# A change to a kernel

A Trainium2 kernel in raw Bass. Each change is traced through the code before it is run; then its result is given, and at the end why.

## The inputs

From the reference program:

~~~python
D_MODEL = 1024
BATCH = 1
SEQ = 256
DEPTH = 2
GRID_W = 64
CTX_LEN = 256
HEAD_DIM = 64
BLOCK = 128
WINDOW = 128
ROPE_BASE = 10000.0
NORM_EPS = 1e-6
NEG_INF = -1e30
N_BRANCH = 4
BRANCH_WIDTH = 256
RW_HEADS = 4
RW_WIDTH = RW_HEADS * HEAD_DIM
RW_DECAY_LORA = 64
RW_AAA_LORA = 64
RW_MV_LORA = 32
RW_GATE_LORA = 128
RW_GN_EPS = 64e-5
SW_HEADS = 4
SW_KV_HEADS = 2
MLA_HEADS = 4
MLA_NOPE = 64
MLA_ROPE = 32
MLA_V = 64
MLA_Q_RANK = 256
MLA_KV_RANK = 128
GA_HEADS = 4
GA_KV_HEADS = 2
D_FF = 3584
N_EXPERTS = 8
TOP_K = 2
D_FF_EXPERT = 3584
MOE_BLOCK = 128
IN_WIDTHS = (4 * RW_WIDTH,
             SW_HEADS * HEAD_DIM, SW_KV_HEADS * HEAD_DIM, SW_KV_HEADS * HEAD_DIM,
             MLA_Q_RANK, MLA_KV_RANK, MLA_ROPE,
             GA_HEADS * HEAD_DIM, GA_KV_HEADS * HEAD_DIM, GA_KV_HEADS * HEAD_DIM,
             N_BRANCH * D_MODEL)
kernel_name = 'hybrid_flow_backbone'
~~~

The reference program's inputs, by name, type and shape:

~~~text
x: float32 [1, 256, 1024]
c: float32 [1, 1024]
ctx: float32 [1, 256, 1024]
c_ctx: float32 [1024]
w_mod: float32 [2, 1024, 6144]
b_mod: float32 [2, 6144]
norm1: float32 [2, 1024]
norm2: float32 [2, 1024]
w_in: float32 [2, 1024, 6560]
w_branch: float32 [2, 4, 256, 1024]
w_out: float32 [2, 1024, 1024]
rw_mu: float32 [2, 2, 1024]
rw_w0: float32 [2, 2, 256]
rw_w1: float32 [2, 2, 256, 64]
rw_w2: float32 [2, 2, 64, 256]
rw_a0: float32 [2, 2, 256]
rw_a1: float32 [2, 2, 256, 64]
rw_a2: float32 [2, 2, 64, 256]
rw_v0: float32 [1, 256]
rw_v1: float32 [1, 256, 32]
rw_v2: float32 [1, 32, 256]
rw_g1: float32 [2, 256, 128]
rw_g2: float32 [2, 128, 256]
rw_k_k: float32 [2, 256]
rw_k_a: float32 [2, 256]
rw_r_k: float32 [2, 256]
rw_ln_w: float32 [2, 256]
rw_ln_b: float32 [2, 256]
sw_sink: float32 [2, 4]
mla_q_norm: float32 [2, 256]
mla_w_uq: float32 [2, 256, 384]
mla_kv_norm: float32 [2, 128]
mla_w_ukv: float32 [2, 128, 512]
ga_q_norm: float32 [2, 64]
ga_k_norm: float32 [2, 64]
ffn_w1: float32 [1, 1024, 3584]
ffn_w3: float32 [1, 1024, 3584]
ffn_w2: float32 [1, 3584, 1024]
moe_router: float32 [1, 1024, 8]
moe_w1: float32 [1, 8, 1024, 3584]
moe_w3: float32 [1, 8, 1024, 3584]
moe_w2: float32 [1, 8, 3584, 1024]
final_norm: float32 [1024]
~~~

## The kernel

This version passes the check below. Parts that the changes do not touch are left out, as marked.

~~~python
import numpy as np
import concourse.bass as bass
from concourse import mybir
from contextlib import ExitStack
P = 128
D = 1024
KD = D // P
CTX = 256
LAT = 256
TOK = CTX + LAT
DEPTH = 2
UW = 2048
UC = UW // KD
RING = 4
# ... lines 15 to 27 left out
MOD_UNITS = 6 * D // UC
# ... lines 29 to 34 left out
for _name, _w in (("c", 8), ("cc", 8), ("b_mod", 96), ("norm1", 16), ("norm2", 16), ("final", 8), ("mu", 32),
                  ("w0", 8), ("a0", 8), ("v0", 2), ("k_k", 4), ("k_a", 4), ("r_k", 4), ("ln_w", 4), ("ln_b", 4),
                  ("mla_q", 4), ("mla_kv", 2), ("ga_q", 2), ("ga_k", 2), ("sink", 8), ("eps", 1), ("eps_kk", 1),
# ... lines 38 to 47 left out
NSM = _n
CN = {}
# ... lines 50 to 54 left out
    CN[_name] = _n
    _n += _w
NCN = _n
FIRST_CN = CN["ident"]
PROJ_UNITS, MERGE_UNITS, OUT_UNITS = 10, 20, 4
# ... lines 60 to 66 stand in the diff
NORM_MOD_TILES = ((0, 4, 16), (30, 34))
# ... lines 68 to 77 stand in the diff
                    for at, mods, rest in zip(ATTENTION_IN, ATTENTION_MODS,
                                              (MERGE_UNITS + OUT_UNITS + FFN_IN_UNITS + FFN_OUT_UNITS,
                                               MERGE_UNITS + OUT_UNITS)))
assert LAYER_UNITS[1][-1] == DENSE_UNITS - 1
HALVES = [(u, b) for units in LAYER_UNITS for u in units for b in range(2)]
LAYER_END = (2 * len(LAYER_UNITS[0]), len(HALVES))
LAYER_START = (0, LAYER_END[0])
ATT_AT, GATE_AT = 8, 2 * PROJ_UNITS
OUT_AT = GATE_AT + 2 * MERGE_UNITS
# ... lines 87 to 93 stand in the diff
KK_, G_, KS_, TMP_ = 0, 2, 4, 6
TH_, AH_, GH_, VH_ = 16, 17, 18, 19
LW_, Q_, A_, KDIR_ = 20, 22, 24, 26
HATS_ = 28
Y_, VT_ = 18, 14
# ... lines 99 to 105 left out
ROWS = 43
LOGIT_ROWS = ROWS
MT, SG, MTMP = 20, 30, 38
NSQ, NR = {"n1": 16, "n2": 30, "final": 30}, {"n1": 24, "n2": 38, "final": 38}
IN_ORDER = (6, 7, 2, 3, 4, 5, 0, 1)
# ... lines 111 to 116 left out
        rows, cols = key
        return self.ap[rows, cols.start - CTX:cols.stop - CTX]
class Book:
    def __init__(self, known):
        self.known, self.marks, self.count, self.known_next = known, {}, {}, {}
    def tick(self, sem, *step):
        self.count[sem.name] = self.count.get(sem.name, 0) + 1
        self.marks[step] = (sem.name, self.count[sem.name])
        return sem, 1
    def same(self, step, other):
        self.marks[other] = self.marks[step]
    def again(self, sem):
        self.count[sem.name] = 0
    def reached(self, sem):
        return self.count.get(sem.name, 0)
def backbone(nc, wstream, small, vecs, consts, router, xin, out, known):
# ... lines 133 to 135 left out
    with ctx:
        def sb(name, shape, dt=F32):
            return ctx.enter_context(nc.sbuf_tensor(name, shape, dt))
        def sem(name):
            return ctx.enter_context(nc.semaphore(name))
        ring = sb("ring", [P, RING, UW])
        high_at = nc.sbuf_base
        ring_at = high_at - 4 * RING * UW
        sb("weights_high_room", [P, 4, HALF])
        xT = sb("xT", [P, KD, TOK])
        hT_at = nc.sbuf_base
        hT = sb("hT", [P, KD, TOK])
# ... lines 148 to 150 left out
        sm = sb("sm", [P, NSM])
        vec = sb("vec", [P, NVEC])
        cn = sb("cn", [P, NCN])
        csil = sb("csil", [P, KD, 32])
        modT = sb("modT", [P, DEPTH, 48, 2])
# ... lines 156 to 166 left out
        nm = sb("nm", [P, 4])
        dn = sb("dn", [P, 4])
        es = sb("es", [P, 4])
        rs = sb("rs", [P, 4])
        bank = [ctx.enter_context(nc.psum_tensor(f"bank{i}", [P, TOK], F32)) for i in range(8)]
        unit_loaded = [sem(f"unit_loaded{i}") for i in range(RING)]
        moe_loaded = [sem(f"moe_loaded{i}") for i in range(MOE_RING)]
        unit_used = sem("unit_used")
# ... lines 175 to 180 stand in the diff
        pooled = sem("pooled")
        tick = book.tick
        by_name = {s.name: s for s in (unit_used, products, vectors, scalars, pooled)}
        def done(*step):
            name, value = book.known.get(step, ("products", 1))
            return by_name[name], value
        def T(i, n=1):
            return arena[:, i, :] if n == 1 else arena[:, i:i + n, :]
        def V(name, i=0, n=1):
            return vec[:, VEC[name] + i:VEC[name] + i + n]
        def C(name, n=128, at=0):
            return cn[:, CN[name] + at:CN[name] + at + n]
        def S(name, at=0, n=128):
            return sm[:, SM[name] + at:SM[name] + at + n]
# ... lines 195 to 256 left out
        router_w = sb("router_w", [P, KD, 32])
# ... lines 258 to 272 left out
        wh = part("weights_high", [P, 4, HALF], high_at)
        ring_low = part("weights_low", [P, RING, UW], ring_at)
        more = T(25, 12).rearrange("p a b -> p (a b)").rearrange("p (s w) -> p s w", s=MOE_RING - RING)
        more_low = part("more_weights_low", [P, MOE_RING - RING, UW], tile_at(25))
        def split_tiles(name, i, n=KD):
            return part(name, [P, n, TOK], tile_at(i))
        h_low = part("h_low", [P, KD, TOK], hT_at)
        h_parts = {"rwkv": (split_tiles("h_high_rwkv", 28), split_tiles("h_low_rwkv", 36)),
                   "attention": (split_tiles("h_high_attention", 28), split_tiles("h_low_attention", 36)),
                   "gates": (split_tiles("h_high_gates", 8), h_low),
                   "ffn": (split_tiles("h_high_ffn", 30), h_low)}
        y_high = (split_tiles("y_high0", 16, 4), split_tiles("y_high1", 40, 4))
        y_low = split_tiles("y_low", 0)
        m_high, m_low = split_tiles("m_high", 8), split_tiles("m_low", MT)
# ... lines 287 to 292 stand in the diff
            s = q % MOE_RING
            return (ring[:, s, :], ring_low[:, s, :]) if s < RING else (more[:, s - RING, :], more_low[:, s - RING, :])
        more_high = part("more_weights_high", [P, UW], tile_at(37))
        def moe_high(q):
            a = q % AHEAD
# ... lines 298 to 307 left out
        ys = part("y_rows_high", [P, D], tile_at(21))
        yl = part("y_rows_low", [P, D], tile_at(41))
# ... lines 310 to 312 left out
        e_products, e_scalars, e_vectors = sem("e_products"), sem("e_scalars"), sem("e_vectors")
        moe_used = sem("moe_used")
# ... lines 315 to 317 left out
        def in_pass(i, *step):
            name, value = book.known.get(step, ("e_products", 1))
            s = by_name[name]
            return s, (i + 1) * per_pass(s) + value
        block = ctx.enter_context(nc.Block())
# ... lines 323 to 331 stand in the diff
            norm_mods_at = {LAYER_UNITS[0][OUT_AT // 2] + RING: (0, done("branch product", 0, 31)),
                            LAYER_UNITS[0][DOWN_AT // 2] + RING: (1, done("w3", 0, FT - 1))}
            for u in range(RING, DENSE_UNITS):
                if u in norm_mods_at:
                    part_, room_free = norm_mods_at[u]
                    sp.wait_ge(*room_free)
                    for i, t in enumerate(NORM_MOD_TILES[part_]):
                        sp.dma_start(norm_mod_room(t), wstream[NORM_MOD_AT + part_ * len(NORM_MODS[0]) + i])\
                            .then_inc(norm_mods_loaded, 16)
                sp.wait_ge(unit_used, u - RING + 1)
# ... lines 342 to 347 stand in the diff
                else:
                    sp.wait_ge(*done("root", ("n2", 1)))
                sp.dma_start(moe_slot(s)[0], wstream[DENSE_UNITS + s]).then_inc(moe_loaded[s], 16)
            with sp.Fori(1, EXPERTS * MOE_UNITS // MOE_RING) as i:
                for s in range(MOE_RING):
                    sp.wait_ge(moe_used, MOE_RING * i + (MOE_UNITS + s - MOE_RING + 1))
                    sp.dma_start(moe_slot(s)[0], wstream[MOE_RING * i + (DENSE_UNITS + s)]).then_inc(moe_loaded[s], 16)
            sp.wait_ge(*done("over"))
            again = sp.value_load(over_i[0:1, 0:1], min_val=0, max_val=3)
            def load(first, j, q):
                s = q % MOE_RING
                sp.wait_ge(moe_used, j * MOE_UNITS + ((EXPERTS + 1) * MOE_UNITS + q - MOE_RING + 1))
                sp.dma_start(moe_slot(s)[0], wstream[first + q]).then_inc(moe_loaded[s], 16)
            def first_unit(j):
                e = sp.value_load(over_i[0:1, bass.ds(j + 1, 1)], min_val=0, max_val=EXPERTS - 1)
                return sp.snap(e * MOE_UNITS + DENSE_UNITS)
# ... lines 364 to 366 left out
            with sp.If(again > 0):
                with sp.Fori(0, again) as j:
# ... lines 369 to 374 left out
            for k in (0, KD // 2):
                sp.wait_ge(*done("final", k + KD // 2 - 1))
                sp.dma_start(out[:, k:k + KD // 2, :], hT[:, k:k + KD // 2, CTX:TOK]).then_inc(out_stored, 16)
            sp.wait_ge(out_stored, 32)
        @block.tensor
        def _(pe):
# ... lines 381 to 387 left out
            def next_half():
# ... lines 389 to 392 left out
                return j, wh[:, j % 4, :], ring_low[:, u % RING, cols]
# ... lines 394 to 397 left out
            def project(o, w, stage, l, cols, width=P):
                high, low = h_parts[stage]
                for k in range(KD):
                    pe.wait_ge(*done("h low", stage, l, k))
# ... lines 402 to 404 left out
            def mod_row(l, m, b):
                u = MOD_AT[l, m]
                pe.wait_ge(unit_loaded[u % RING], 16 * (u // RING + 1))
                mod_row_of(ring[:, u % RING, :], b).then_inc(*tick(unit_used, "mod row product", l, m))
            def norm_mod_row(part_, i):
                (l, m), b = NORM_MODS[part_][i], norm_mods(part_)[1][i]
                pe.wait_ge(norm_mods_loaded, 16 * (len(NORM_MODS[0]) * (1 + part_) - part_))
                mod_row_of(norm_mod_room(NORM_MOD_TILES[part_][i]), b).then_inc(*tick(products, "mod row product", l, m))
            def norm_mod_turns(part_):
                for i, (l, m) in norm_mods(part_)[0]:
                    mod_turn(l, m, i, norm_mods(part_)[1][i])
            def mod_row_of(w, b):
                for k in range(KD):
                    for c in range(2):
                        g = 2 * (k % 2) + c
                        at = k * UC + c * P
                        ins = mm(bank[b][32 * g:32 * g + 32, 0:P], csil[:, k, :], w[:, at:at + P], k < 2, k >= KD - 2)
                return ins
            def mod_turn(l, m, half, b):
# ... lines 424 to 442 stand in the diff
                    ins = mm(bank[b][:, cols], C("ones"), T(NSQ[tag[0]] + k)[:, cols], k == 0, k == KD - 1)
                if KD - 1 in some:
                    ins.then_inc(*tick(products, "mean square", tag))
            def mean_square_of_sum(tag, cols, b):
                pe.wait_ge(*done("square added", tag, KD - 2))
                mm(bank[b][:, cols], C("ones"), T(NSQ[tag[0]])[:, cols], True, False)
# ... lines 449 to 455 stand in the diff
                    pe.wait_ge(*done("h low", stage, l, k))
                    at = slice(k * P, (k + 1) * P)
                    for b, (j, *w) in enumerate(halves):
# ... lines 459 to 470 stand in the diff
                        half_done(project(bank[i % 4][:], w, "rwkv", l, slice(0, TOK)), j, "f product", l, t)
                    if i == 2:
                        inner(l)
                    if i == 3:
                        direction(l, 0)
# ... lines 476 to 482 left out
            def inner(l):
                pe.wait_ge(small_loaded, 16 * (l + 1))
                pe.wait_ge(const_loaded, 32)
                for k in range(2):
                    pe.wait_ge(*done("shift", l, 6 + k))
                for n, name in enumerate(("w1", "a1", "g1") + (("v1",) if l else ())):
# ... lines 489 to 502 left out
            def second_decays(l):
                half_rows = slice(HD, 2 * HD)
                for j in range(2):
                    pe.wait_ge(*done("f0", l, IN_ORDER[4 + j]))
# ... lines 507 to 514 left out
            def kk_sums(l):
                for j in range(2):
                    pe.wait_ge(*done("decay", l, 0, j))
                    pe.wait_ge(*done("kk square", l, j))
# ... lines 519 to 675 left out
            def solve(l, n):
# ... lines 677 to 684 left out
                pe.wait_ge(*done("masked D", l, n))
# ... lines 686 to 690 left out
                else:
                    second_rates(l)
                    for i in (6, 7):
                        pe.wait_ge(*done("f0", l, IN_ORDER[i]))
# ... lines 695 to 761 left out
            def attention_in(l):
# ... lines 763 to 772 left out
                def head_var(j):
                    pe.wait_ge(*done("y square", l, j))
# ... lines 775 to 781 left out
                def norm_sum(n):
                    name, tiles, width = norm_jobs[n]
                    cols = slice(key_only(l, name), TOK)
                    pe.wait_ge(*(done("y root", l, n) if n < 2 else done("k taken", l, n - 2)))
                    for i in range(len(tiles)):
                        pe.wait_ge(*done("prep square", l, n, i))
# ... lines 788 to 790 left out
                def q_up(h):
                    pe.wait_ge(*(done("branch a", l, h) if h < 2 else done("prep root", l, h - 2)))
# ... lines 793 to 807 left out
                def rotate(n):
# ... lines 809 to 817 left out
                    else:
                        pe.wait_ge(*(done("prep root", l, n + 1) if n else done("k taken", l, 3)))
# ... lines 820 to 823 left out
                both = []
# ... lines 825 to 880 left out
            def attention(l):
# ... lines 882 to 937 left out
                for n in range(steps_of(l)):
                    if n < len(pairs):
                        scores(n)
                    for i, m in enumerate(mods_at(l, n)):
                        if m:
                            pe.wait_ge(*done("mod", *mods[m - 1]))
# ... lines 944 to 959 left out
            def merge(l):
                cols = slice(lo(l), TOK)
                last = len(pairs_of(l)) - 1
                for cp in range(4):
# ... lines 964 to 967 left out
                    both = [next_half() for _ in range(2)]
# ... lines 969 to 1009 left out
            def dense_ffn(l):
                pe.wait_ge(*done("mod", *NORM_MODS[0][-1]))
# ... lines 1012 to 1049 left out
            pe.wait_ge(const_loaded, 16)
# ... lines 1051 to 1066 left out
            pe.wait_ge(router_loaded, 16)
# ... lines 1068 to 1197 left out
        def _(act):
            act.dma_start(cn[:, 0:FIRST_CN], consts[:, 0:FIRST_CN]).then_inc(const_loaded, 16)
            def f(o, i, func, **kw):
                return nc.scalar.activation(o, i, func, **kw)
            def own():
                act.wait_ge(scalars, book.reached(scalars))
            def root(o, i, scale, eps, *step):
                f(o, i, ACT.Sqrt, scale=scale, bias=eps).then_inc(*tick(scalars, *step))
            def square(tag, k, cols):
                f(T(NSQ[tag[0]] + k)[:, cols], xT[:, k, cols], ACT.Square).then_inc(*tick(scalars, "square", tag, k))
            def rms_root(tag, cols, b):
                act.wait_ge(*done("mean square", tag))
                root(T(NR[tag[0]])[:, cols], bank[b][:, cols], 1.0 / D, V("eps"), "root", tag)
# ... lines 1211 to 1222 left out
            def h_high(stage, l, k, cols):
                high, _ = h_parts[stage]
                f(high[:, k, cols], hT[:, k, cols], ACT.Copy).then_inc(*tick(scalars, "h high", stage, l, k))
            def modulate(l, which, cols_of, stage=None, some=range(KD)):
                for k in some:
                    act.wait_ge(*done("x scaled", (f"n{which}", l), k))
                    act.wait_ge(*done("gains", l, which - 1, k // 2))
                    act.wait_ge(*done("mod", l, EARLY_MODS // 2 + k // 2 if which == 1 else MOD_UNITS - 1))
                    for n, (cols, s) in enumerate(cols_of):
                        ins = f(hT[:, k, cols], hT[:, k, cols], ACT.Identity, scale=gain[:, l, which - 1, k, s:s + 1],
                                bias=modT[:, l, (which - 1) * 24 + k, s:s + 1])
                    ins.then_inc(*tick(scalars, "h", l, which, k))
                    if stage and k > some[0] + 1:
                        act.wait_ge(*done("h", l, which, k - 1))
                        h_high(stage, l, k - 1, slice(0, TOK))
                    if stage and k == some[0]:
                        act.wait_ge(*done("h", l, which, k))
                        h_high(stage, l, k, slice(0, TOK))
                if stage:
                    act.wait_ge(*done("h", l, which, some[-1]))
                    h_high(stage, l, some[-1], slice(0, TOK))
            split = [0]
            def weights_high(upto):
                while split[0] < upto:
                    j = split[0]
                    split[0] += 1
                    u, cols = half_at(j)
                    act.wait_ge(unit_loaded[u % RING], 16 * (u // RING + 1))
                    if j >= 4:
                        act.wait_ge(*done("used", j - 4))
                    f(wh[:, j % 4, :], ring[:, u % RING, cols], ACT.Copy).then_inc(*tick(scalars, "weights high", j))
            act.wait_ge(vec_loaded, 16)
            f(csil[:, :, 0:2], V("c", 0, 16).rearrange("p (s k) -> p k s", s=2), ACT.Silu).then_inc(*tick(scalars, "silu c"))
            def mod_row(l, m, half, b):
                act.wait_ge(*done("mod row product", l, m))
                f(T(ROWS)[:, half * P:(half + 1) * P], bank[b][:, 0:P], ACT.Copy).then_inc(*tick(scalars, "mod row", l, m))
            def mod_bias(l, m, b):
                act.wait_ge(*done("mod product", l, m))
                for c in range(2):
                    ins = f(modT[:, l, 2 * m + c, :], bank[b][:, UC + 2 * c:UC + 2 * c + 2], ACT.Identity,
                            bias=V("b_mod", 48 * l + 2 * m + c))
                ins.then_inc(*tick(scalars, "mod", l, m))
            def take_norm_mods(part_):
                for i, (l, m) in norm_mods(part_)[0]:
                    mod_row(l, m, i, norm_mods(part_)[1][i])
# ... lines 1268 to 1292 stand in the diff
            for l in range(DEPTH):
                at, end = LAYER_START[l], LAYER_END[l]
                if l == 1:
                    squares(("n1", l), slice(0, TOK), (0, 2), 0, at, KD - 1)
                    take_norm_mods(1)
                    modulate(l, 1, both, "rwkv")
                weights_high(at + 4)
                act.wait_ge(*done("shift weights", l))
                def inner():
                    for n, (name, func, dst) in enumerate((("w1", ACT.Tanh, TH_), ("a1", ACT.Copy, AH_),
# ... lines 1303 to 1306 left out
                def decays(d):
                    for j in range(2):
                        act.wait_ge(*done("decay product", l, d, j))
                        f(X(d, LW_, j), bank[j if d else 4 + j][:], ACT.Sigmoid, bias=V("w0", l * 4 + d * 2 + j))\
                            .then_inc(*tick(scalars, "decay", l, d, j))
                def rates(d):
                    for j in range(2):
                        act.wait_ge(*done("rate product", l, d, j))
                        f(X(d, A_, j), bank[6 + j][:], ACT.Sigmoid, bias=V("a0", l * 4 + d * 2 + j))\
# ... lines 1316 to 1339 left out
                def gates_up():
# ... lines 1341 to 1343 left out
                    if l:
                        for j, tile in enumerate((GH_, VH_)):
                            act.wait_ge(*done("v product", l, j))
                            f(T(tile), bank[4 + j][:], ACT.Sigmoid, bias=V("v0", j)).then_inc(*tick(scalars, "v gate", l, j))
                for i, t in enumerate(IN_ORDER):
                    act.wait_ge(*done("f product", l, t))
                    if i in RAW_BEFORE:
                        act.wait_ge(*done("shift", l, IN_ORDER[RAW_BEFORE[i]]))
# ... lines 1352 to 1442 left out
                for j in range(2):
                    act.wait_ge(*done("y centred", l, j))
                    f(T(TMP_ + j)[:, cols], T(Y_ + j)[:, cols], ACT.Square).then_inc(*tick(scalars, "y square", l, j))
# ... lines 1446 to 1449 left out
                for j in range(2):
                    act.wait_ge(*done("y scaled", l, j))
                    f(T(Y_ + j)[:, cols], T(Y_ + j)[:, cols], ACT.Identity, scale=V("ln_w", 2 * l + j),
                      bias=V("ln_b", 2 * l + j)).then_inc(*tick(scalars, "y affine", l, j))
# ... lines 1454 to 1461 left out
                def norm_squares(n):
# ... lines 1463 to 1465 left out
                    for i, t in enumerate(tiles):
                        f(T(SQ[n] + i)[:, ncols], T(t)[:, ncols], ACT.Square).then_inc(*tick(scalars, "prep square", l, n, i))
# ... lines 1468 to 1533 left out
                def row_of(m):
                    if m >= 2:
                        act.wait_ge(*done("mod product", *mods[m - 2]))
# ... lines 1537 to 1574 left out
                if l == 0:
                    act.dma_start(sm[:], small[1]).then_inc(small_loaded, 16)
# ... lines 1577 to 1610 left out
            def expert_pass(i):
# ... lines 1612 to 1627 left out
                for p in range(PAIRS):
# ... lines 1629 to 1631 left out
                    f(gact[:, p % 2, :], bank[3 + p % 2][:, 0:UC], ACT.Silu).then_inc(*tick(e_scalars, "silu", p))
# ... lines 1633 to 1673 left out
        def _(dve):
# ... lines 1675 to 1677 left out
            def step(ins, *name):
                ins.then_inc(*tick(vectors, *name))
            fresh = [0]
            def chain(ins):
                fresh[0] += 1
                ins.then_inc(*tick(vectors, "chain", fresh[0]))
                own()
            def gains(l, which, pair=None):
                first, count = (0, KD) if pair is None else (2 * pair, 2)
                dve.wait_ge(*done("mod", l, (MOD_UNITS - 1 if which else EARLY_MODS - 1) if pair is None else
                                  EARLY_MODS // 2 + pair))
                sc = modT[:, l, 24 * which + 8 + first:24 * which + 8 + first + count, :]
                g = V(("norm1", "norm2")[which], KD * l + first, count).unsqueeze(2).to_broadcast([P, count, 2])
                step(vx.scalar_tensor_tensor(gain[:, l, which, first:first + count], sc, 1.0, g, ALU.add, ALU.mult),
                     "gains", l, which, first // 2)
# ... lines 1693 to 1713 stand in the diff
            split = [0]
            def weights_low(upto):
                while split[0] < upto:
                    j = split[0]
                    split[0] += 1
                    u, cols = half_at(j)
                    dve.wait_ge(*done("weights high", j))
                    step(vx.tensor_tensor(ring_low[:, u % RING, cols], ring[:, u % RING, cols],
                                          wh[:, j % 4, :].bitcast(F32), ALU.subtract), "weights low", j)
            def h_low(stage, l, k, cols):
                high, low = h_parts[stage]
                dve.wait_ge(*done("h high", stage, l, k))
                step(vx.tensor_tensor(low[:, k, cols], hT[:, k, cols], high[:, k, cols].bitcast(F32), ALU.subtract),
                     "h low", stage, l, k)
            def h_lows(stage, l, cols):
                for k in range(KD):
                    h_low(stage, l, k, cols)
            def shift_weights(l):
                chain(vx.tensor_tensor(mu0[:], V("mu", 16 * l, 8), V("mu", 16 * l + 8, 8), ALU.add))
                chain(vx.tensor_scalar(mu0[:], mu0[:], -1.0, 1.0, ALU.mult, ALU.add))
                step(vx.tensor_scalar(omka[:], V("k_a", 2 * l, 2), -1.0, 1.0, ALU.mult, ALU.add), "shift weights", l)
            def features(l):
                at = LAYER_START[l]
                weights_low(at + 4)
                for i, t in enumerate(IN_ORDER):
# ... lines 1739 to 1741 left out
                    chain(vx.scalar_tensor_tensor(o[:, :, 1:], raw[:, :, :-1], V("mu", 16 * l + t), o[:, :, 1:],
                                                  ALU.mult, ALU.add))
                    step(vx.scalar_tensor_tensor(o[:, :, :-1], raw[:, :, 1:], V("mu", 16 * l + 8 + t), o[:, :, :-1],
                                                 ALU.mult, ALU.add), "shift", l, t)
# ... lines 1746 to 1753 left out
                    if i == 4:
                        dve.wait_ge(*done("kk root", l))
# ... lines 1756 to 1759 left out
                    if i == 5:
# ... lines 1761 to 1771 left out
                        dve.wait_ge(*done("f product", l, IN_ORDER[6]))
# ... lines 1773 to 1886 left out
            def mask_blocks(l, n):
# ... lines 1888 to 1891 left out
                for p in range(2):
# ... lines 1893 to 1896 left out
                    vx.tensor_tensor(EC[:, 0, own_heads], x[:, 0], mask("far" + low, HD, 2), ALU.mult)                        .then_inc(*tick(vectors, "masked D", l, n))
                dve.wait_ge(*done("masked D", l, n))
                step(vx.tensor_tensor(FG_of[n % 2][:, 0], DD[:, 1], mask("eye64"), ALU.add), "F1", l, n)
            def add(l, n, kind, b, at, name):
# ... lines 1901 to 1961 left out
            def head_norm(l):
# ... lines 1963 to 1972 left out
                for j in range(2):
                    dve.wait_ge(*done("y root", l, j))
# ... lines 1975 to 1985 left out
            def attention_prep(l):
                at, lat = LAYER_START[l] + ATT_AT, slice(CTX, TOK)
                def norm(n):
                    name, tiles, width = norm_jobs[n]
                    cols = slice(key_only(l, name), TOK)
                    dve.wait_ge(*done("prep root", l, n))
# ... lines 1992 to 2022 left out
            def attention(l):
                pairs = pairs_of(l)
                scale = [HD ** -0.5, 96 ** -0.5, HD ** -0.5]
                def both(n):
# ... lines 2027 to 2073 left out
            def add_square(tag, k, cols):
                dve.wait_ge(*done("square", tag, k))
                own()
                total = T(NSQ[tag[0]])[:, cols]
                step(vx.tensor_tensor(total, total, T(NSQ[tag[0]] + k)[:, cols], ALU.add), "square added", tag, k)
            def merge(l):
# ... lines 2080 to 2090 left out
                for n in range(32):
                    cp, i, c = n // 8, n % 8 // 2, n % 2
                    if n % 8 == 0:
                        weights_low(at + GATE_AT + 10 * cp + 12)
# ... lines 2095 to 2100 left out
                    else:
                        chain(vx.tensor_tensor(T(MTMP)[:, cols], T(SG + n % 8)[:, cols], bank[4 + n % 4][:, cols],
                                               ALU.mult))
                        step(vx.tensor_tensor(m, m, T(MTMP)[:, cols], ALU.add), "merged", l, n)
# ... lines 2105 to 2109 left out
                weights_low(at + OUT_AT + 4)
                for t in range(KD):
# ... lines 2112 to 2117 left out
                    if t >= 2:
                        add_square(("n2", l), t - 1, cols)
                    weights_low(min(at + OUT_AT + t + 5, at + OUT_AT + KD))
                    if l == 0 and t >= KD // 2:
                        weights_low(at + FFN_AT + t - KD // 2 + 1)
            step(vx.memset(csil[:, :, 2:32], 0.0), "csil rest")
            dve.wait_ge(vec_loaded, 16)
            for l in range(DEPTH):
# ... lines 2126 to 2132 stand in the diff
                attention_prep(l)
                attention(l)
                gains(l, 1)
                merge(l)
                scale_x(("n2", l), slice(lo(l), TOK), l, None if l else "ffn")
                if l == 0:
                    at = LAYER_START[l]
                    weights_low(at + FFN_AT + 4)
# ... lines 2141 to 2144 left out
                    for t in range(FT):
                        if t % 2 == 0:
                            weights_low(at + FFN_AT + 2 * t + 6)
# ... lines 2148 to 2150 left out
                        weights_low(at + FFN_AT + (2 * t + 7 if t % 2 == 0 else 2 * t + 6))
                        if t >= FT - 4:
                            hidden_low(t - FT + 4)
                    for k in range(FT):
                        weights_low(at + DOWN_AT + k + 1)
                        if k >= 4:
                            hidden_low(k)
                    for t in range(KD):
                        dve.wait_ge(*done("down product", l, t))
                        residual(l, 2, t, bank[t])
                        if t >= 2:
                            add_square(("n1", 1), t - 1, slice(0, TOK))
                    weights_low(LAYER_START[1] + 2)
# ... lines 2164 to 2240 left out
                def low(q):
                    dve.wait_ge(*in_pass(i, "high", q))
                    rest(q).then_inc(*tick(e_vectors, "low", q))
# ... lines 2244 to 2315 left out
            dve.wait_ge(*done("root", ("final",)))
# ... lines 2317 to 2321 left out
def layouts(x, ctx, c, c_ctx, w_mod, b_mod, norm1, norm2, w_in, w_branch, w_out, rw_mu, rw_w0, rw_w1, rw_w2,
# ... lines 2323 to 2333 left out
    def side_by_side(tiles):
        nonlocal n
        stream[n].reshape(P, KD, UC)[:] = tiles.transpose(1, 0, 2)
        n += 1
    def by_columns(m, c0=0, c1=None):
        t = m.reshape(-1, P, m.shape[1])
        for a in range(c0, m.shape[1] if c1 is None else c1, UC):
            put(t[:, :, a:a + UC])
    def swap_heads(cols):
        return np.concatenate([np.arange(HD) + cols + HD * h for h in (0, 2, 1, 3)])
    def projections(l):
        w = w_in[l]
        t = w.reshape(KD, P, -1)
        for i in IN_ORDER[::2]:
            put(t[:, :, i * P:i * P + UC])
# ... lines 2349 to 2354 left out
    def merge(l):
        gates = w_in[l].reshape(KD, P, -1)[:, :, 2464:]
        wb = w_branch[l].reshape(KD, P, D)
        for cp in range(4):
            for i in range(4):
                put(gates[:, :, i * D + cp * UC:i * D + (cp + 1) * UC])
            put(wb[:, :, cp * UC:(cp + 1) * UC])
        by_columns(w_out[l])
    def by_rows(m):
        nonlocal n
        for a in range(0, m.shape[0], 2 * P):
            stream[n].reshape(P, 2, D)[:] = m[a:a + 2 * P].reshape(2, P, D).transpose(1, 0, 2)
# ... lines 2367 to 2373 stand in the diff
        modulation(*lm)
    merge(0)
    for a in range(0, FF, UC):
        put(ffn_w1[0].reshape(KD, P, FF)[:, :, a:a + UC])
        put(ffn_w3[0].reshape(KD, P, FF)[:, :, a:a + UC])
    by_rows(ffn_w2[0])
    projections(1)
    for lm in ATTENTION_MODS[1]:
        modulation(*lm)
    merge(1)
    assert n == DENSE_UNITS
    e = stream[n:NORM_MOD_AT].reshape(EXPERTS, MOE_UNITS, P, UW)
    for i in range(EXPERTS):
        wide = e[i, :2 * PAIRS].reshape(PAIRS, 2, P, KD // 2, 2, UC)
        for n, m in enumerate((moe_w1, moe_w3)):
            wide[:, :, :, :, n] = m[0, i].reshape(2, KD // 2, P, PAIRS, UC).transpose(3, 0, 2, 1, 4)
        e[i, 2 * PAIRS:].reshape(PAIRS, P, 2, D)[:] = moe_w2[0, i].reshape(PAIRS, 2, P, D).transpose(0, 2, 1, 3)
# ... lines 2391 to 2396 stand in the diff
        def fill(name, m):
            small[l, :m.shape[0], SM[name]:SM[name] + m.shape[1]] = m
        def two(m):
            return m.reshape(2, P, -1).transpose(1, 0, 2).reshape(P, -1)
        fill("w1", two(np.concatenate([rw_w1[l, 0], rw_w1[l, 1]], 1)))
# ... lines 2402 to 2416 left out
    for name, v in (("c", c), ("cc", c_ctx), ("b_mod", b_mod), ("norm1", norm1), ("norm2", norm2),
# ... lines 2418 to 2423 left out
    vecs[:, VEC["eps"]], vecs[:, VEC["eps_kk"]], vecs[:, VEC["eps_gn"]] = 1e-6, 1e-12, 64e-5
    tokens = np.concatenate([ctx[0], x[0]], 0)
    xin = np.ascontiguousarray(tokens.reshape(TOK, KD, P).transpose(2, 1, 0))
    router = np.zeros((P, KD, 32), np.float32)
    router[:, :, :EXPERTS] = moe_router[0].reshape(KD, P, EXPERTS).transpose(1, 0, 2)
    return stream, small, vecs, router, xin
def constants():
    cn = np.zeros((P, NCN), np.float32)
    def put(name, m):
        cn[:m.shape[0], CN[name]:CN[name] + m.shape[1]] = m
    row, col = np.arange(P)[:, None], np.arange(P)[None, :]
# ... lines 2435 to 2478 left out
def kernel(**inputs):
    import concourse.bacc as bacc
    from concourse.bass_utils import run_bass_kernel_spmd as run
    stream, small, vecs, router, xin = layouts(**{k: np.asarray(v) for k, v in inputs.items()})
    arrays = {"wstream": stream, "small": small, "vecs": vecs, "consts": constants(), "router": router, "xin": xin}
    steps = {}
    for _ in range(2):
        nc = bacc.Bacc("TRN2", target_bir_lowering=False, num_devices=1)
        aps = [nc.dram_tensor(k, a.shape, mybir.dt.from_np(a.dtype), kind="ExternalInput").ap()
               for k, a in arrays.items()]
        out = nc.dram_tensor("out", (P, KD, LAT), F32, kind="ExternalOutput").ap()
        steps = backbone(nc, *aps, out, steps)
# ... lines 2491 to 2493 left out
~~~

## The check

Each version is built for the chip and then run in the instruction-level simulator with its race detector on. The run must end, and the outputs must be finite and agree with the reference within bounds. A version can fail by a data race, a semaphore race, a deadlock, NaN or inf, wrong values, a read of memory that it has not written, or a refusal by the build. The simulator fills memory that was never written with NaN and refuses most reads of bytes that still belong to an earlier tile. The race detector takes semaphore waits and drains, with what follows from them, as order. Queue order serves between TensorE's matmuls and transposes, except in the row-tile case below; on another engine it does not order a compute instruction's write after an earlier compute instruction's read, whatever the distance. It also counts as data races, when nothing orders them, two engines on one PSUM bank and 32-partition quadrant, reads included; two matmuls from different row tiles of one tiling mode into one bank and quadrant; and two Pool instructions in which different Q7 cores both read or both write the same 16 partitions, the cores being counted from each operand's start partition. A wait on an engine's compute instruction covers its earlier compute instructions. Most reads of SBUF or PSUM bytes last written under another tensor's name are refused, padding included.

## Change 1, to the kernel above

~~~diff
--- before.py
+++ after.py
@@ -60,7 +60,8 @@
 MIXER_UNITS = PROJ_UNITS + MERGE_UNITS + OUT_UNITS
 FFN_IN_UNITS, FFN_OUT_UNITS = 2 * PAIRS, FT // 2
 NORM_MOD_COUNT = 5
-DENSE_UNITS = 2 * MOD_UNITS - NORM_MOD_COUNT + 2 * MIXER_UNITS + FFN_IN_UNITS + FFN_OUT_UNITS
+EARLY_RING = 4
+DENSE_UNITS = EARLY_RING + 2 * (MOD_UNITS - 2 * D // UC) + 2 * D // UC - NORM_MOD_COUNT + 2 * MIXER_UNITS + FFN_IN_UNITS + FFN_OUT_UNITS
 EARLY_MODS = 2 * D // UC
 EARLY_ORDER = [m for pair in range(EARLY_MODS // 2) for m in (pair, EARLY_MODS // 2 + pair)]
 NORM_MODS = ([(1, EARLY_MODS + n) for n in range(3)], [(1, EARLY_MODS + 3 + n) for n in range(2)])
@@ -68,10 +69,10 @@
 assert NORM_MOD_COUNT == sum(len(mods) for mods in NORM_MODS)
 ATTENTION_MODS = ([(0, m) for m in range(EARLY_MODS, MOD_UNITS)] + [(1, m) for m in range(EARLY_MODS)],
                   [(1, m) for m in range(EARLY_MODS + NORM_MOD_COUNT, MOD_UNITS)])
-ATTENTION_IN = [EARLY_MODS + PROJ_UNITS]
+ATTENTION_IN = [EARLY_RING + PROJ_UNITS]
 ATTENTION_IN.append(ATTENTION_IN[0] + len(ATTENTION_MODS[0]) + MERGE_UNITS + OUT_UNITS + FFN_IN_UNITS + FFN_OUT_UNITS
                     + PROJ_UNITS)
-MOD_AT = {(0, m): n for n, m in enumerate(EARLY_ORDER)}
+MOD_AT = {(0, m): n for n, m in enumerate(EARLY_ORDER[:EARLY_RING])}
 for _at, _mods in zip(ATTENTION_IN, ATTENTION_MODS):
     MOD_AT.update({lm: _at + n for n, lm in enumerate(_mods)})
 LAYER_UNITS = tuple([at - PROJ_UNITS + u for u in range(PROJ_UNITS)] + [at + len(mods) + u for u in range(rest)]
@@ -87,7 +88,8 @@
 FFN_AT = 2 * MIXER_UNITS
 DOWN_AT = FFN_AT + 2 * FFN_IN_UNITS
 NORM_MOD_AT = DENSE_UNITS + EXPERTS * MOE_UNITS
-ALL_UNITS = NORM_MOD_AT + NORM_MOD_COUNT
+EARLY_AT = NORM_MOD_AT + NORM_MOD_COUNT
+ALL_UNITS = EARLY_AT + EARLY_MODS - EARLY_RING
 assert MOE_UNITS % MOE_RING == 0 and MOE_UNITS % AHEAD == 0
 NT = 44
 R_, K_, V_, Z_ = 8, 10, 12, 14
@@ -175,6 +177,7 @@
         x_loaded, vec_loaded, const_loaded = sem("x_loaded"), sem("vec_loaded"), sem("const_loaded")
         small_loaded, router_loaded, out_stored = sem("small_loaded"), sem("router_loaded"), sem("out_stored")
         norm_mods_loaded = sem("norm_mods_loaded")
+        early_mod_loaded = [sem(f"early_mod_loaded{i}") for i in range(EARLY_MODS - EARLY_RING)]
         products = sem("products")
         vectors = sem("vectors")
         scalars = sem("scalars")
@@ -287,6 +290,10 @@
         hid_high, hid_low = split_tiles("hid_high", 38, 4), split_tiles("hid_low", 0, FT)
         def norm_mod_room(t):
             return T(t, 4).rearrange("p a b -> p (a b)")
+        def early_room(i):
+            return norm_mod_room(4 * i)
+        def early_banks(n):
+            return 4 + n % 2, 6 + n % 2
         def norm_mods(part_):
             return list(enumerate(NORM_MODS[part_])), ((5, 6, 7), (1, 2))[part_]
         def moe_slot(q):
@@ -323,9 +330,9 @@
         @block.sync
         def _(sp):
             sp.dma_start(vec[:], vecs).then_inc(vec_loaded, 16)
+            for k in (0, KD // 2):
+                sp.dma_start(xT[:, k:k + KD // 2, :], xin[:, k:k + KD // 2, :]).then_inc(x_loaded, 16)
             for u in range(RING):
-                if u == 1:
-                    sp.dma_start(xT[:], xin).then_inc(x_loaded, 16)
                 sp.dma_start(ring[:, u, :], wstream[u]).then_inc(unit_loaded[u], 16)
             scratch = {units[0] + u: l for l, units in enumerate(LAYER_UNITS) for u in (5, 6, 7)}
             assert all(u % RING for u in scratch)
@@ -342,6 +349,13 @@
                 if u in scratch:
                     sp.wait_ge(*done("hats", scratch[u], 1, 1))
                 sp.dma_start(ring[:, u % RING, :], wstream[u]).then_inc(unit_loaded[u % RING], 16)
+                if u == RING:
+                    for i in range(EARLY_MODS - EARLY_RING):
+                        sp.dma_start(early_room(i), wstream[EARLY_AT + i]).then_inc(early_mod_loaded[i], 16)
+                if u == RING + 1:
+                    sp.dma_start(cn[:, FIRST_CN:NCN], consts[:, FIRST_CN:NCN]).then_inc(const_loaded, 16)
+                    sp.dma_start(sm[:], small[0]).then_inc(small_loaded, 16)
+                    sp.dma_start(router_w[:], router).then_inc(router_loaded, 16)
             for s in range(MOE_RING):
                 if s < RING:
                     sp.wait_ge(unit_used, DENSE_UNITS - (DENSE_UNITS - 1 - s) % RING)
@@ -424,19 +438,39 @@
                 pe.wait_ge(*done("mod row", l, m))
                 mm(bank[b][:, UC:UC + 4], T(ROWS)[:, half * P:(half + 1) * P], C("sel", 4))\
                     .then_inc(*tick(products, "mod product", l, m))
+            def early_row(n):
+                m, b = EARLY_ORDER[n], early_banks(n)[0]
+                if n < EARLY_RING:
+                    mod_row(0, m, b)
+                else:
+                    pe.wait_ge(early_mod_loaded[n - EARLY_RING], 16)
+                    mod_row_of(early_room(n - EARLY_RING), b).then_inc(*tick(products, "mod row product", 0, m))
+            def early_turn(n):
+                if n >= 2:
+                    pe.wait_ge(*done("mod", 0, EARLY_ORDER[n - 2]))
+                mod_turn(0, EARLY_ORDER[n], n % 2, early_banks(n)[1])
             def first_modulation():
                 pe.wait_ge(*done("csil rest"))
-                for n in range(EARLY_MODS + 1):
-                    if n < EARLY_MODS:
-                        if n >= 2:
-                            pe.wait_ge(*done("mod row", 0, EARLY_ORDER[n - 2]))
-                        mod_row(0, EARLY_ORDER[n], n % 2)
-                    if n >= 1:
-                        if n >= 3:
-                            pe.wait_ge(*done("mod", 0, EARLY_ORDER[n - 3]))
-                        mod_turn(0, EARLY_ORDER[n - 1], (n - 1) % 2, 3 - n % 2)
+                for n in range(EARLY_RING):
+                    early_row(n)
                     if n == 0:
-                        mean_square(("n1", 0), slice(0, TOK), 4)
+                        mean_square_of_sum(("n1", 0), slice(0, TOK), 2)
+                    early_turn(n)
+                early_row(EARLY_RING)
+                project_two(bank[0:2], "rwkv", 0, *(("f product", 0, t) for t in IN_ORDER[0:2]), between=early_steps)
+            def early_steps(k):
+                if k == 0:
+                    early_turn(4)
+                    early_row(5)
+                if k == 1:
+                    early_turn(5)
+                if k == 2:
+                    early_row(6)
+                if k == 3:
+                    early_turn(6)
+                if k == 4:
+                    early_row(7)
+                    early_turn(7)
             def mean_square(tag, cols, b=0, some=range(KD)):
                 for k in some:
                     pe.wait_ge(*done("square", tag, k))
@@ -449,7 +483,7 @@
                 pe.wait_ge(*done("square", tag, KD - 1))
                 mm(bank[b][:, cols], C("ones"), T(NSQ[tag[0]] + KD - 1)[:, cols], False, True)\
                     .then_inc(*tick(products, "mean square", tag))
-            def project_two(o, stage, l, *steps):
+            def project_two(o, stage, l, *steps, between=None):
                 halves = [next_half() for _ in range(2)]
                 high, low = h_parts[stage]
                 for k in range(KD):
@@ -459,12 +493,14 @@
                         ins = three(o[b][:], (w[0][:, at], w[1][:, at]), (high[:, k, :], low[:, k, :]), k == 0, k == KD - 1)
                         if k == KD - 1:
                             half_done(ins, j, *steps[b])
+                    if between:
+                        between(k)
             def rwkv_in(l):
                 if l:
                     pe.wait_ge(*done("mod", *NORM_MODS[1][-1]))
                     project_two(bank[0:2], "rwkv", l, *(("f product", l, t) for t in IN_ORDER[0:2]))
                 for i, t in enumerate(IN_ORDER):
-                    if i >= 2 * l:
+                    if i >= 2:
                         j, *w = next_half()
                         if i >= 4:
                             pe.wait_ge(*done("f0", l, IN_ORDER[i - 4]))
@@ -1268,25 +1304,14 @@
                 for i, (l, m) in norm_mods(part_)[0]:
                     mod_bias(l, m, norm_mods(part_)[1][i])
             both = [(slice(0, CTX), 1), (slice(CTX, TOK), 0)]
-            for n in range(EARLY_MODS + 1):
-                if n < EARLY_MODS:
-                    if n >= 2:
-                        act.wait_ge(*done("mod product", 0, EARLY_ORDER[n - 2]))
-                    mod_row(0, EARLY_ORDER[n], n % 2, n % 2)
-                if n >= 1:
-                    mod_bias(0, EARLY_ORDER[n - 1], 3 - n % 2)
-                if n == 0:
-                    act.wait_ge(x_loaded, 16)
-                    for k in range(KD):
-                        square(("n1", 0), k, slice(0, TOK))
-                    rms_root(("n1", 0), slice(0, TOK), 4)
-                if n == EARLY_MODS:
-                    weights_high(1)
-                if n >= 4 and n % 2 == 0:
-                    modulate(0, 1, both, "rwkv", range(0 if n == 4 else n - 2, n))
-            act.dma_start(cn[:, FIRST_CN:NCN], consts[:, FIRST_CN:NCN]).then_inc(const_loaded, 16)
-            act.dma_start(sm[:], small[0]).then_inc(small_loaded, 16)
-            act.dma_start(router_w[:], router).then_inc(router_loaded, 16)
+            f(nm[:, 3:4], V("eps"), ACT.Sqrt)
+            act.wait_ge(x_loaded, 32)
+            for k in range(KD):
+                square(("n1", 0), k, slice(0, TOK))
+            rms_root(("n1", 0), slice(0, TOK), 2)
+            modulate(0, 1, both, "rwkv", range(2))
+            weights_high(2)
+            modulate(0, 1, both, "rwkv", range(2, KD))
             def first_high(q):
                 act.wait_ge(moe_loaded[q], 16)
                 f(moe_high(q), moe_slot(q)[0], ACT.Copy).then_inc(*tick(scalars, "first high", q))
@@ -1693,21 +1718,71 @@
                 if pair is None:
                     for other in range(1, KD // 2):
                         book.same(("gains", l, which, 0), ("gains", l, which, other))
+            def early_row(n):
+                m = EARLY_ORDER[n]
+                dve.wait_ge(*done("mod row product", 0, m))
+                if n >= 2:
+                    dve.wait_ge(*done("mod product", 0, EARLY_ORDER[n - 2]))
+                step(vx.tensor_copy(T(ROWS)[:, n % 2 * P:(n % 2 + 1) * P], bank[early_banks(n)[0]][:, 0:P]), "mod row", 0, m)
+            def early_mod(n):
+                m = EARLY_ORDER[n]
+                dve.wait_ge(*done("mod product", 0, m))
+                step(vx.tensor_tensor(modT[:, 0, 2 * m:2 * m + 2, :],
+                                      bank[early_banks(n)[1]][:, UC:UC + 4].rearrange("p (c s) -> p c s", c=2),
+                                      V("b_mod", 2 * m, 2).unsqueeze(2).to_broadcast([P, 2, 2]), ALU.add), "mod", 0, m)
+            def first_scale():
+                tag, cols = ("n1", 0), slice(0, TOK)
+                def scaled(k):
+                    step(vx.tensor_tensor(hT[:, k, cols], xT[:, k, cols], T(NR["n1"])[:, cols], ALU.mult), "x scaled", tag, k)
+                def low(k):
+                    h_low("rwkv", 0, k, cols)
+                for k in range(1, KD - 1):
+                    add_square(tag, k, cols)
+                for n in range(2):
+                    early_row(n)
+                    early_mod(n)
+                dve.wait_ge(*done("root", tag))
+                chain(vx.reciprocal(T(NR["n1"])[:, cols], T(NR["n1"])[:, cols]))
+                gains(0, 0, 0)
+                scaled(0)
+                scaled(1)
+                early_row(2)
+                scaled(2)
+                early_mod(2)
+                early_row(3)
+                scaled(3)
+                early_mod(3)
+                gains(0, 0, 1)
+                low(0)
+                weights_low(1)
+                early_row(4)
+                weights_low(2)
+                scaled(4)
+                low(1)
+                early_mod(4)
+                early_row(5)
+                scaled(5)
+                low(2)
+                early_mod(5)
+                gains(0, 0, 2)
+                scaled(6)
+                early_row(6)
+                scaled(7)
+                low(3)
+                low(4)
+                early_mod(6)
+                early_row(7)
+                early_mod(7)
+                gains(0, 0, 3)
+                for k in range(5, KD):
+                    low(k)
             def scale_x(tag, cols, l=None, stage=None):
                 if tag == ("n2", 1):
                     vx.memset(acc[:, 6:8, :], 0.0)
                 dve.wait_ge(*done("root", tag))
                 chain(vx.reciprocal(T(NR[tag[0]])[:, cols], T(NR[tag[0]])[:, cols]))
-                early = tag == ("n1", 0)
-                if early:
-                    gains(0, 0, 0)
-                    gains(0, 0, 1)
                 for k in range(KD + 4 if stage else KD):
                     if k >= 4 and stage:
-                        if early and k in (8, 10):
-                            gains(0, 0, k // 2 - 2)
-                            if k == 10:
-                                weights_low(1)
                         h_low(stage, l, k - 4, slice(0, TOK))
                     if k < KD:
                         step(vx.tensor_tensor(hT[:, k, cols], xT[:, k, cols], T(NR[tag[0]])[:, cols], ALU.mult), "x scaled", tag, k)
@@ -2126,7 +2201,10 @@
                 if l:
                     gains(l, 0)
                 shift_weights(l)
-                scale_x(("n1", l), slice(0, TOK), l, "rwkv")
+                if l == 0:
+                    first_scale()
+                else:
+                    scale_x(("n1", l), slice(0, TOK), l, "rwkv")
                 features(l)
                 scans(l)
                 head_norm(l)
@@ -2367,7 +2445,7 @@
             n += 1
     def modulation(l, m):
         side_by_side(w_mod[l].reshape(KD, P, 6 * D)[:, :, m * UC:(m + 1) * UC])
-    for m in EARLY_ORDER:
+    for m in EARLY_ORDER[:EARLY_RING]:
         modulation(0, m)
     projections(0)
     for lm in ATTENTION_MODS[0]:
@@ -2391,6 +2469,8 @@
     n = NORM_MOD_AT
     for lm in NORM_MODS[0] + NORM_MODS[1]:
         modulation(*lm)
+    for m in EARLY_ORDER[EARLY_RING:]:
+        modulation(0, m)
     assert n == ALL_UNITS
     small = np.zeros((DEPTH, P, NSM), np.float32)
     for l in range(DEPTH):
~~~

### Trace

1. Hunks in order.
   - Constants: `EARLY_RING = 4`. `DENSE_UNITS`, `ATTENTION_IN`, `MOD_AT` and `ALL_UNITS` change, and `EARLY_AT` is new.
   - Semaphores: four `early_mod_loaded`.
   - Helpers: `early_room(i)` is arena tiles 4i to 4i+3. `early_banks(n)` is (4+n%2, 6+n%2).
   - SP: x comes in two DMAs. Early rooms load after unit 4. Second consts, small and router load after unit 5.
   - PE: `early_row`, `early_turn` and `early_steps`. The mean square moves to bank 2. `project_two` gets `between`. `rwkv_in` starts at i = 2 for both layers.
   - ACT: the modulation loop and three DMAs go. A Sqrt into `nm[:, 3:4]`, a wait for x at 32, `weights_high(2)` and a split `modulate` come.
   - DVE: it now copies rows and adds the bias (`mod row`, `mod`). `first_scale` replaces `scale_x` for layer 0.
   - Layout: four early units stay first, four go to the end.

2. Unit counts. MOD_UNITS is 24 and EARLY_MODS is 8. The dense total is 4 + 32 + 8 - 5 = 39, plus 2·34 + 28 + 14, giving 149. `ATTENTION_IN[0]` is 14 and `ATTENTION_IN[1]` is 14+24+20+4+28+14+10 = 114. The last layer-1 unit is 114+11+23 = 148, so the assert holds. Every later unit moves by 4, so `u % RING` keeps its residue. Scratch units are 9, 10, 11 and 109, 110, 111, none at slot 0. The stream is filled with `EARLY_ORDER[:4]` first and `EARLY_ORDER[4:]` after the norm mods. `EARLY_AT + i` therefore meets `early_row(4 + i)`.

3. Do the early rooms collide? They are tiles 0 to 15, each 4·512 = 2048 words = UW. Squares use 16 to 23, the root 24, `h_high_rwkv` 28 to 35, `h_low_rwkv` 36 to 43. Later feature writes to tiles 0 to 15 follow `f product`, ticked at k = 7 of `project_two`; the last room read is `early_row(7)` at `between(4)`. Write and read both go through `T(...)`, one name. Any Pool write there at the start is in left-out lines.

4. ROWS is tile 43, which is also `low` at k = 7. That last `low(k)` follows `early_mod(7)`, whose `dve.wait_ge(*done("mod product", 0, m))` covers PE's last ROWS read. Between rows, `if n >= 2` waits for product n-2 before reusing a half.

5. PSUM rows. `early_row(2)` rewrites bank 4 after `early_turn(0)` waited for `mod row` 0, the DVE read. Rows 4 and 5 follow turns 2 and 3, row 6 turn 4, row 7 turn 5. Turn n into bank 6+n%2 waits for `mod` of n-2. Project banks 0 and 1 are separate, so a first-matmul flag in 4 to 7 clears nothing there; the Trainium skill confines the clear to the written bank and quadrants.

6. Bank 2: ACT reads the mean square in `rms_root`. PE writes bank 2 again at i = 2, after `h low`, which descends from the root. Banks 6 (in `inner`) and 7 (after it) follow `shift`, a later DVE tick than `early_mod(7)`. No two engines are left unordered on a bank.

7. Mean square by sum. DVE adds squares 1 to 6 into tile 16, each with `own()`. PE waits for `square added` 6, then for square 7, and multiplies tiles 16 and 23. Together that is all eight.

8. Deadlock walk.
   - PE runs row 0, then waits for DVE's sums, which need ACT's squares and x at 32. Both are free.
   - DVE takes rows and mods 0 and 1, the root, then `gains(0,0,0)`, needing m = 4 = `EARLY_ORDER[1]`.
   - ACT modulates k 0, 1 and splits unit 4. That needs `unit_loaded[0]` at 32, and SP needs only `unit_used` 1.
   - DVE gets `low(0)`, `weights_low(1)`, row 4 (PE issued it before `project_two`), `weights_low(2)`, `low(1)`. Then `early_mod(4)` needs PE k = 0, which needs h low 0 and both halves: all earlier.
   - Row 5 is issued at k = 0. `early_mod(5)` needs k = 1, thus low 1: earlier. Row 6 needs low 2: earlier.
   - `low(3)` needs ACT at k = 4: x scaled 4 and gains 2, both earlier. `low(4)` needs ACT at k = 5, with scaled 5 earlier.
   - `early_mod(6)` needs low 3; row 7 and `early_mod(7)` need low 4. `low(5)` needs gains 3, just issued.
   The chain ends. SP's u = 8 waits for unit 4, whose companion rooms were already issued at u = 4.

9. ACT's `modulate` over `range(2)` emits high 0 and 1. Over `range(2, 8)` it emits 2, then 3 to 6 at k = 4 to 7, then 7. Each is emitted once. Bias m = k//2 sits one DVE tick before the awaited `mod` 4 + k//2, so it is covered.

10. Is `const_loaded` at 16 ambiguous, now that SP issues the second DMA? SP does so after `unit_used` ≥ 2, a PE tick of row 1. `pe.wait_ge(const_loaded, 16)` stands in PE's main code, before left-out lines 1051 to 1066; if the modulation call lies there, as the C("sel") need implies, the wait has passed. `x_loaded` carries two DMAs and is awaited at the full 32. For `small_loaded`, PE awaits 16 in `inner(0)`, while `small[1]` is issued late in layer 0; its exact preceding waits are left out.

11. The removed ACT loop held waits on `mod product`; DVE's `early_row` has them now. Does PE still see `silu c`? The old first row had no ACT wait in the printed function either, so its wait is in left-out lines the diff leaves alone.

12. Operands. `early_mod` has one PSUM input [P,2,2], an SBUF broadcast [P,2,2], and output `modT[:, 0, 2m:2m+2, :]`. That is legal, since only a second PSUM tensor input is forbidden. The row copy reads all 128 partitions, written by four 32-row groups. The Sqrt reads `V("eps")` after `vec_loaded`. Its `nm` write carries no tick, but later ACT ticks that DVE awaits cover it.

13. `rwkv_in(0)` skips i 0 and 1, which `first_modulation` made into banks 0 and 1 from halves 0 and 1. The f product names match and no half is taken twice.

14. Weighing. No fault follows from printed lines. The riskiest new access is the ROWS tile shared with `low(7)`, closed by `early_mod(7)`'s wait; next is the split issue of `const_loaded`, closed by `unit_used` ≥ 2. Hidden Pool or constant waits leave some doubt. The forecast is that the version should pass.

Verdict before the run: it passes the check (chance of passing: 82 in 100).

### Result

The version passed the check. It also gave the right result on a Trainium2 chip.

## Why change 1 passed

A near version failed with a semaphore race:

~~~text
SemaphoreRace: PE (I-1095) waits for semaphore $119 early_mods_loaded >= 16, which can be met by SP (I-87) (incremented it to 16) and also by SP (I-90) (incremented it to 64): on hardware the wait may pass after either.
~~~

From that version to this one:

~~~diff
--- before.py
+++ after.py
@@ -178,5 +178,5 @@
         small_loaded, router_loaded, out_stored = sem("small_loaded"), sem("router_loaded"), sem("out_stored")
         norm_mods_loaded = sem("norm_mods_loaded")
-        early_mods_loaded = sem("early_mods_loaded")
+        early_mod_loaded = [sem(f"early_mod_loaded{i}") for i in range(EARLY_MODS - EARLY_RING)]
         products = sem("products")
         vectors = sem("vectors")
@@ -352,5 +352,5 @@
                 if u == RING:
                     for i in range(EARLY_MODS - EARLY_RING):
-                        sp.dma_start(early_room(i), wstream[EARLY_AT + i]).then_inc(early_mods_loaded, 16)
+                        sp.dma_start(early_room(i), wstream[EARLY_AT + i]).then_inc(early_mod_loaded[i], 16)
                 if u == RING + 1:
                     sp.dma_start(cn[:, FIRST_CN:NCN], consts[:, FIRST_CN:NCN]).then_inc(const_loaded, 16)
@@ -444,5 +444,5 @@
                     mod_row(0, m, b)
                 else:
-                    pe.wait_ge(early_mods_loaded, 16 * (n - EARLY_RING + 1))
+                    pe.wait_ge(early_mod_loaded[n - EARLY_RING], 16)
                     mod_row_of(early_room(n - EARLY_RING), b).then_inc(*tick(products, "mod row product", 0, m))
             def early_turn(n):
~~~

The change most easily breaks at the four late modulation loads. `sync` issues four DMAs back to back with no wait between them, and the tensor engine reads each room as soon as its own load is due. Here each load increments `early_mod_loaded[i]`, and `pe.wait_ge(early_mod_loaded[n - EARLY_RING], 16)` can be met only by that load's full count of 16.

In the near version all four used `early_mods_loaded`, with waits at 16, 32, 48 and 64. The message says the wait for 16 can be met by SP (I-87), which brought the semaphore to 16, and also by SP (I-90), which brought it to 64.

The rule comes from both the message and the Trainium skill, "DMA: Bandwidth & Descriptors". A DMA's increment of 16 is made of pieces from engines that finish independently, so a later DMA in flight can fill a count meant for an earlier one. The remedy stated there is one semaphore per in-flight slot.

Sharing stays sound where the wait takes the whole total: `act.wait_ge(x_loaded, 32)` covers both halves of x. The near version was not run on a chip; by that page, `early_row(4)` could multiply weights that had not landed.

The trace in hindsight. The forecast was right, but the trace reached it without testing the real risk. Step 1 lists "four `early_mod_loaded`", and no later step asks why four loads need four semaphores. Step 10 tests shared counts only for `const_loaded`, `x_loaded` and `small_loaded`, and step 14 ranks the ROWS tile as riskiest.

Step 9 is false in "one DVE tick before": `mod row` of n = 1 lies between the first two `mod` ticks, so the gap is two there, and four for the pair n = 4, 5. The bias is still covered.

Steps 6 (banks 6 and 7), 10 and 11 rested partly on left-out lines. The pass settles their doubts for the check.

To carry over. When a change issues several DMAs without waits between them and consumers use them one by one, check that each partial wait has its own semaphore. A shared one is sound only where each increment that the wait does not count is ordered after the wait or after the increments that it counts, as when the wait takes the total of all loads on it.
